# A change to a kernel

A Trainium2 kernel in raw Bass. Each change is traced through the code before it is run; then its result is given, and at the end why.

## The inputs

From the reference program:

~~~python
D_MODEL = 1024
BATCH = 1
SEQ = 2048
DEPTH = 2
DEC_BATCH = 8
DEC_SEQ = 8
PAST_LEN = 16384
PAGE_SIZE = 128
N_EVEN = (DEPTH + 1) // 2
N_ODD = DEPTH // 2
RET_HEADS = 4
RET_DK = 64
RET_DV = 128
RET_CHUNK = 64
RET_ROPE_BASE = 10000.0
RET_Q = RET_HEADS * RET_DK
RET_V = RET_HEADS * RET_DV
RWKV_HEADS = 8
RWKV_N = 64
RWKV_W = RWKV_HEADS * RWKV_N
RWKV_LORA_W = 64
RWKV_LORA_A = 64
RWKV_GN_EPS = 64e-5
SHIFT_W = 3 * RWKV_W + RWKV_LORA_W + RWKV_LORA_A
GDN_HEADS = 8
GDN_DK = 128
GDN_DV = 128
GDN_CONV = 4
GDN_CHUNK = 64
GDN_QK = GDN_HEADS * GDN_DK
GDN_VW = GDN_HEADS * GDN_DV
GDN_QKV = 2 * GDN_QK + GDN_VW
E_IN = 2 * RET_Q + 2 * RET_V + SHIFT_W + RWKV_W
E_MIX = RET_V + RWKV_W
O_IN = GDN_QKV + GDN_VW + 2 * GDN_HEADS
O_MIX = GDN_VW
NORM_EPS = 1e-6
L2_EPS = 1e-12
kernel_name = 'hybrid_retention_rwkv7_gdn_step'
~~~

The reference program's inputs, by name, type and shape:

~~~text
x_prompt: float32 [1, 2048, 1024]
x_sample: float32 [8, 8, 1024]
state_ret: float32 [1, 8, 4, 64, 128]
state_rwkv: float32 [1, 8, 8, 64, 64]
state_shift: float32 [1, 8, 1664]
state_gdn: float32 [1, 8, 8, 128, 128]
state_conv: float32 [1, 8, 3, 3072]
norm_e: float32 [1, 1024]
w_in_e: float32 [1, 1024, 3712]
rwkv_mu: float32 [1, 1664]
rwkv_w0: float32 [1, 512]
rwkv_w2: float32 [1, 64, 512]
rwkv_a0: float32 [1, 512]
rwkv_a2: float32 [1, 64, 512]
rwkv_kk: float32 [1, 512]
rwkv_ka: float32 [1, 512]
rwkv_rk: float32 [1, 8, 64]
rwkv_ln_w: float32 [1, 512]
rwkv_ln_b: float32 [1, 512]
ret_norm_w: float32 [1, 512]
w_out_e: float32 [1, 1024, 1024]
norm_o: float32 [1, 1024]
w_in_o: float32 [1, 1024, 4112]
gdn_conv_w: float32 [1, 4, 3072]
gdn_a_log: float32 [1, 8]
gdn_dt_bias: float32 [1, 8]
gdn_norm_w: float32 [1, 128]
w_out_o: float32 [1, 1024, 1024]
final_norm: float32 [1024]
~~~

## The kernel

This version passes the check below. Parts that the changes do not touch are left out, as marked.

~~~python
import concourse.bass as bass
import numpy as np
from concourse import mybir
from contextlib import ExitStack
F32 = mybir.dt.float32
F32R = mybir.dt.float32r
ALU = mybir.AluOpType
ACT = mybir.ActivationFunctionType
AXX = mybir.AxisListType.X
P = 128
D = 1024
KD = D // P
SEQ, DEC_B, DEC_T = 2048, 8, 8
# ... lines 14 to 23 stand in the diff
W = WH * WN
NSH = (3 * W + 128) // P
E_TOK = 2 * RH * RDK + 2 * RH * RDV + W
GH, GD = 8, 128
NQ = 3 * GH
GCONV = 4
HALO = GCONV - 1
# ... lines 31 to 37 stand in the diff
def end_phase(nc, sems):
# ... lines 39 to 63 stand in the diff
        def sb(n, shape):
# ... lines 65 to 107 stand in the diff
            nc.gpsimd.memset(eps[:], NORM_EPS)
            nc.gpsimd.memset(ident[:], 0.0)
# ... lines 110 to 326 stand in the diff
    return ap.unsqueeze(len(shape)).to_broadcast(shape + [n])
def bc1(ap, n):
    shape = list(ap.shape)
    return ap.unsqueeze(1).to_broadcast([shape[0], n] + shape[1:])
LEVELS = [1 << j for j in range(7)]
def seg_tables(seg):
    t = np.arange(P)
    same = (t[:, None] // seg) == (t[None, :] // seg)
    strict = (same & (t[:, None] < t[None, :])).astype(np.float32)
    incl = (same & (t[:, None] <= t[None, :])).astype(np.float32)
# ... lines 337 to 344 left out
        for half in range(2):
# ... lines 346 to 357 left out
def first_blocks(dve, nc, IL, TT, lev, done):
# ... lines 359 to 361 left out
    nc.vector.tensor_tensor(TT[:, :, 1, :], IL[:], bc1(lev[:, 0:P], 8), ALU.mult).then_inc(done, 1)
LT_COLS = 8 * P
Q = 32
# ... lines 365 to 376 left out
def rotary_table():
    half = RDK // 2
    step = np.arange(half, dtype=np.float32) * (np.float32(1.0) / np.float32(half - 1))
# ... lines 380 to 387 left out
def mix_even_phase(nc, t_in, out):
    ctx = ExitStack()
    sems = []
    with ctx:
        def sb(n, shape):
            return ctx.enter_context(nc.sbuf_tensor(f"me_{n}", shape, F32))
        def sem(n):
            return new_semaphore(nc, sems, f"me_{n}")
        tok = [sb(f"tok{j}", [P, E_TOK]) for j in range(2)]
        sh = [sb(f"sh{j}", [P, NSH, P + 1]) for j in range(2)]
        rot = [sb(f"rot{j}", [P, RDK]) for j in range(2)]
        x_sb = [sb(f"x{j}", [P, D]) for j in range(2)]
# ... lines 400 to 404 left out
        par = sb("par", [P, NSH + 5 * 4])
# ... lines 406 to 408 left out
        ident = lev[:, 7 * P:8 * P]
# ... lines 410 to 426 left out
        ks = sb("ks", [P, RH, RDK])
        att = sb("att", [P, RH, P])
        s_ret = sb("s_ret", [P, 2, 2, RDV])
        xs = sb("xs", [P, NSH, P])
# ... lines 431 to 458 left out
        last = sb("last", [P, NSH])
# ... lines 460 to 472 left out
        s_w = sem("output_weights_loaded")
        s_in = [sem(f"tile{j}_loaded") for j in range(2)]
        s_x = [sem(f"x{j}_loaded") for j in range(2)]
# ... lines 476 to 536 left out
        def _(sp):
            def load_in(j, row):
                for dst, src in ((sh[j][:], t_in["ch_e"][:, :, bass.ds(row + (FRONT - 1), P + 1)]),
                                 (tok[j][:], t_in["tok_e"][bass.ds(row, P), :]), (rot[j][:], t_in["rot"][bass.ds(row, P), :])):
                    sp.dma_start(dst, src).then_inc(s_in[j], 16)
            def load_x(j, row):
                sp.dma_start(x_sb[j][:], t_in["x"][bass.ds(row, P), :]).then_inc(s_x[j], 16)
            def store(t, row):
                t.wait("h_ready")
                sp.dma_start(out["h"][bass.ds(row, P), :], x_sb[t.half][:]).then_inc(E["h_stored"], 16)
            load_in(0, 0)
            for dst, src in ((tab, "tab_e"), (lev, "lev"), (pair, "pair"), (seqs, "seqs"), (par, "par_e"),
                             (rows, "rows_e"), (lora, "lora")):
                sp.dma_start(dst[:], t_in[src]).then_inc(s_c, 16)
# ... lines 551 to 553 left out
            sp.dma_start(w_out[:], t_in["w_out_e"]).then_inc(s_w, 16)
            def step(prev, row):
                for name in ("xs_ready", "gates_ready", "ret_delta_ready"):
                    prev.wait(name)
                load_in(prev.half, row + 2 * P)
                store(prev, row)
                sp.wait_ge(E["h_stored"], prev.n0 * 16)
                load_x(prev.half, row + 2 * P)
# ... lines 562 to 566 left out
            for name in ("xs_ready", "gates_ready", "ret_delta_ready"):
                sp.wait_ge(E[name], PT + 1)
            sp.wait_ge(s_p2c, 4 * PT)
            sp.wait_ge(s_setup2, 1)
            for dst, src in ((tab[:], "tab_s"), (shift_in[:], "shift_s_in"), (srw, "rwkv_s_in"), (sre[1], "ret_s_in1")):
                sp.dma_start(dst, t_in[src]).then_inc(s_smp, 16)
            store(fixed(sp, PT), (PT - 1) * P)
            for half in range(2):
                p0 = 64 * half
                sp.dma_start(out["ret_p"][p0:p0 + 64], s_ret[p0:p0 + 64, :, half, :]).then_inc(s_so, 16)
                sp.dma_start(out["rwkv_p"][p0:p0 + 64], s_wk[p0:p0 + 64, :, half, :]).then_inc(s_so, 16)
            sp.dma_start(out["shift_p"], last[:]).then_inc(s_so, 16)
            sp.wait_ge(E["h_stored"], 16 * PT)
            sp.dma_start(sre[0], t_in["ret_s_in0"]).then_inc(s_smp0, 16)
# ... lines 581 to 588 left out
            sp.wait_ge(E["h_stored"], 16 * NT)
        @block.gpsimd
        def _(pool):
            def mul(o, a, b):
                return nc.gpsimd.tensor_tensor(o, a, b, ALU.mult)
            def prep(t):
# ... lines 595 to 613 left out
                mul(ks[:], qk[:, 4:8, :], bc(T("kdec"), RDK)).then_inc(E["k_scaled"], 1)
# ... lines 615 to 620 left out
                mul(z[:], z[:], bc(par[:, 29:33], P)).then_inc(E["bonus_in"], 1)
# ... lines 622 to 633 left out
            def main(prev, t, nxt):
                if nxt:
                    prep(nxt)
                else:
                    nc.gpsimd.tensor_copy(last[:], sh[1][:, :, P]).then_inc(s_setup2, 1)
# ... lines 639 to 642 left out
            for n in ("rotated", "k_scaled", "q_scaled", "bonus_in", "ret_mixed"):
                pool.sem_inc(E[n], 1)
# ... lines 645 to 648 left out
            pool.wait_ge(s_in[0], (NT + 1) // 2 * N_IN)
# ... lines 650 to 659 left out
        def _(act):
            def A(o, i, f, **kw):
                return nc.scalar.activation(o, i, f, **kw)
            def turned_q_k(t):
# ... lines 664 to 666 left out
                A(qkT[:], heads(bk[0], P), ACT.Copy).then_inc(E["qkT_written"], 1)
            def inputs(t):
# ... lines 669 to 671 left out
                A(tw[64:P, :], xs[64:P, NSH - 1, :], ACT.Copy).then_inc(E["lora_in"], 1)
# ... lines 673 to 708 left out
            def squares(t):
# ... lines 710 to 779 left out
        def _(dve):
# ... lines 781 to 796 left out
            def shift(t):
# ... lines 798 to 805 left out
                last_row, row, new, flat = shift_of(t)
# ... lines 807 to 810 left out
            def shifted(t):
                last_row, row, new, flat = shift_of(t)
# ... lines 813 to 863 left out
            def ret_state(t):
                if not t.sample:
                    t.wait("ret_delta_ready")
                    for b in range(2):
                        for half in range(2):
                            p0 = 64 * half
# ... lines 870 to 877 left out
            def products(t):
                j = t.half
                if not t.sample:
                    t.wait("exps_ready")
                    tt(wk_flat, wk_flat, bc(emid[j][:], 2 * WN), M).then_inc(E["mid_scaled"], 1)
                t.before("y_ready")
                for k in range(4):
                    dve.wait_ge(s_p1, t.four + (k + 1))
                    two = bk[2 + k][:].rearrange("p (h w c) -> p h w c", h=2, w=2)
                    h0 = k // 2 * 4 + k % 2
                    for h in range(2):
                        a = h0 + 2 * h
                        stt(IL[:, a, :], two[:, h, 0, :], n2[j][:, a:a + 1], T("strict"), M, M)
                    tt(G2T[:, h0:h0 + 3:2, :], two[:, :, 1, :], bc1(T("incl"), 2), M).then_inc(s_p1c, 1)
                first_blocks(dve, nc, IL, TT, lev, E["first_T"])
                for k in range(4):
                    dve.wait_ge(s_p2, t.four + (k + 1))
                    h0 = k // 2 * 4 + k % 2
                    tt(MG[:, h0:h0 + 3:2].rearrange("p h w c -> p h (w c)"), heads(bk[(6, 7, 0, 1)[k]], 2 * P),
                       bc1(tab[:, 0:2 * P], 2), M).then_inc(s_p2c, 1)
                dve.drain()
# ... lines 899 to 1139 left out
            def product(t, banks, side, done):
                for k in range(0, 4, 2):
                    for b in (k, k + 1):
                        for h in range(2):
                            p0 = 64 * h
                            last_op = mm(bk[banks[k + h]][:, (b - k) * 256:(b - k + 1) * 256], BK[p0:p0 + 64, side, b, :],
                                         KR[t.half][p0:p0 + 64, b].rearrange("p w c -> p (w c)"))
                            if b > k:
                                last_op.then_inc(done, 1)
            def products(t):
                t.wait("n2_ready")
                t.wait("tok_written")
                t.before("wk_state_new")
                t.wait("o_copied")
                product(t, (2, 3, 4, 5), 0, s_p1)
                if not t.sample:
                    t.wait("ret_state_new")
                t.before("y_copied")
                t.before("u_scaled")
                product(t, (6, 7, 0, 1), 1, s_p2)
                t.wait("first_T")
                pe.wait_ge(s_p1c, t.four + 4)
                for h in range(WH):
                    last_op = turn(bk[2 + h // 4][:, h % 4 * P:(h % 4 + 1) * P], TT[:, h, 1, :])
                last_op.then_inc(E["first_turned"], 1)
                t.wait("T_written")
                pe.wait_ge(s_p2c, t.four + 4)
# ... lines 1167 to 1313 left out
    _, strict, incl = seg_tables(seg)
    same = (t[:, None] // seg == t[None, :] // seg).astype(np.float32)
    return np.concatenate([strict, incl, same - incl, same], 1)
def mix_odd_phase(nc, t_in, out):
    ctx = ExitStack()
    sems = []
    with ctx:
        def sb(n, shape):
            return ctx.enter_context(nc.sbuf_tensor(f"mo_{n}", shape, F32))
        def sem(n):
            return new_semaphore(nc, sems, f"mo_{n}")
        G, H = GH, GH
        CW = P + HALO
        tok = [sb(f"z{j}", [P, D]) for j in range(2)]
# ... lines 1328 to 1332 left out
        ident_sb = sb("ident", [P, P])
        ident = ident_sb[:]
# ... lines 1335 to 1338 left out
        fin = sb("fin", [P, D])
        alog = sb("alog", [P, 2 * H])
        eps = sb("eps", [P, 1])
# ... lines 1342 to 1364 left out
        R = sb("R", [P, H, GD])
        Wv = sb("Wv", [P, H, GD])
        Wd = sb("Wd", [P, H, GD])
        S = sb("S", [P, H, GD])
# ... lines 1369 to 1375 left out
        pieces = [cin1[:, k * D:(k + 1) * D] for k in range(3)] + [h_sb[1][:], tok[1][:]] + [sb("sg", [P, D])[:]] + [a[1][:].rearrange("p h c -> p (h c)") for a in (o1, tokK)]
# ... lines 1377 to 1394 left out
        s_w = sem("output_weights_loaded")
# ... lines 1396 to 1426 left out
        XB, YB = (7, 0), (1, 5)
# ... lines 1428 to 1485 left out
            def step(prev, conv, row):
                sp.wait_ge(s_conv, conv)
                load_in(prev.half, row + 2 * P)
                store(prev, row)
                sp.wait_ge(E["y_stored"], prev.n0 * 16)
                load_late(prev.half, row + 2 * P)
# ... lines 1492 to 1732 left out
        def _(dve):
# ... lines 1734 to 1750 left out
            def taps(t, k, which):
# ... lines 1752 to 1756 left out
                for tap in which:
                    for b in range(8 * k, 8 * k + 8):
                        src, dst = window(t, b, tap)
# ... lines 1760 to 1763 left out
            def silu(t, k):
                dve.wait_ge(s_th, t.three + (k + 1))
                part = c[:, 8 * k:8 * k + 8, :]
# ... lines 1767 to 1785 left out
            def products(t):
                s_ = scales[t.half]
                t.wait("decays_masked")
                for k in range(4):
                    dve.wait_ge(s_p, t.four + (k + 1))
                    two = bk[PB[k]][:].rearrange("p (h w c) -> p h w c", h=2, w=2)
                    tt(AT[:, 2 * k:2 * k + 2, :], two[:, :, 0, :], ED[:, 2 * k:2 * k + 2, :], M)
                    for h in range(2):
                        a = 2 * k + h
                        last_op = stt(IL[:, a, :], two[:, h, 1, :], s_.nbR2[:, a:a + 1], EDs[:, a, :], M, M)
                    last_op.then_inc(s_pc, 1)
                dve.drain()
                for g in range(4):
                    at = slice(g * Q, (g + 1) * Q)
                    tt(ILc[at], IL[at, :, at], bc1(blocks[at, 5, :], H), AD)
                dve.drain()
                tt(TA[:, :, 1, :], ILc[:], bc1(blocks[:, 0, :], H), M)
                dve.drain()
                nc.vector.transpose(TA[:, :, 0, :], TA[:, :, 1, :]).then_inc(E["first_T"], 1)
                if t.sample:
                    for q in range(2):
                        dve.wait_ge(s_ks, q + 1)
                        nc.vector.memset(gmq[:, 4 * q:4 * q + 4, :, NS:P], 0.0)
                        nc.vector.tensor_copy(gmq[:, 4 * q:4 * q + 4, :, 0:NS], bk[3 + q][:].rearrange("p (h w c) -> p h w c", h=4, w=2)).then_inc(s_ksc, 1)
                t.wait("ks_ready")
                t.wait("values_scaled")
                for h in range(H):
                    last_op = stt(R[:, h, :], bk[KB[h // 4]][:, h % 4 * P:(h % 4 + 1) * P], s_.negc[:, h:h + 1], tokV[:, h, :], M, AD)
                last_op.then_inc(E["rhs_ready"], 1)
# ... lines 1815 to 1827 left out
            def diagonals(t):
                for g in range(4):
                    at = slice(g * Q, (g + 1) * Q)
# ... lines 1831 to 1839 left out
            def gates(t):
                gf = gate[:].rearrange("p h c -> p (h c)")
                t.wait("gates_tanh")
                stt(gf, gf, 1.0, tok[t.half][:], AD, M).then_inc(E["gates_ready"], 1)
# ... lines 1844 to 1873 left out
            def final_norm(t):
# ... lines 1875 to 1878 left out
                stt(hj[:], hj[:], fs[:, 2:3], fin[:], M, M).then_inc(E["y_ready"], 1)
# ... lines 1880 to 1960 left out
            dve.sem_inc(s_pro, 1)
# ... lines 1962 to 1973 left out
            dve.sem_inc(s_pro, 1)
            for n in ("gs_ready", "gates_ready", "sums_read", "scales_ready", "first_T", "diagonals_copied", "rhs_ready", "w_ready", "wd_ready", "o_summed",
                      "state_new", "stats_ready", "mixed", "h_ready", "y_ready"):
                dve.sem_inc(E[n], 1)
            dve.wait_ge(s_pro, 6)
            dve.sem_inc(s_pro, 1)
# ... lines 1980 to 1996 left out
        def _(pe):
# ... lines 1998 to 2021 left out
            def products(t):
                t.wait("keys_written")
                t.wait("sums_read")
                t.before("o_summed")
                for k in range(4):
                    for h in (2 * k, 2 * k + 1):
                        last_op = mm(bk[PB[k]][:, h % 2 * 256:(h % 2 + 1) * 256], c[:, 8 + h, :], c[:, h:h + 9:8, :])
                    last_op.then_inc(s_p, 1)
                t.wait("values_written")
                if t.sample:
                    pe.wait_ge(s_smp, 16 * H)
                    for h in range(H):
                        for q in range(DEC_B):
                            o = bk[3 + h // 4][:, h % 4 * P:(h % 4 + 1) * P].rearrange("p (w c) -> p w c", w=2)
                            last_op = mm(o[:, :, 8 * q:8 * q + 8], sg[h][:, q, :], c[:, h:h + 9:8, 8 * q:8 * q + 8])
                        if h % 4 == 3:
                            last_op.then_inc(s_ks, 1)
                    pe.wait_ge(s_ksc, 2)
                else:
                    t.before("state_new")
                for which, base, name in ((1, KB, "ks_ready"), (0, QB, "qs_ready")):
                    for h in range(H):
                        o = bk[base[h // 4]][:, h % 4 * P:(h % 4 + 1) * P]
                        if t.sample:
                            last_op = mm(o, gmq[:, h, which, :], ident)
                        else:
                            last_op = mm(o, c[:, 8 * which + h, :], S[:, h, :])
                    last_op.then_inc(E[name], 1)
                t.wait("first_T")
                pe.wait_ge(s_pc, t.four + 4)
            def quarter(g):
                return slice(g * Q, (g + 1) * Q)
            def level_X(t, k, b):
                if b == 2 * Q:
                    t.wait("diagonals_copied")
                for q in range(2):
# ... lines 2058 to 2061 left out
                    pe.sem_inc(s_pass, 1)
                    for h in range(4 * q, 4 * q + 4):
                        e = h % 4
                        if b < Q:
                            for g in range(4):
                                at = quarter(g)
                                last_op = mm(bk[XB[q]][at, e * Q:(e + 1) * Q], ILc[at, h, :], TA[at, h, 0, :])
                        elif b == Q:
                            for g in (0, 2):
                                at, to = quarter(g), quarter(g + 1)
# ... lines 2072 to 2075 left out
            def level_T(t, k, b):
                for q in range(2):
                    pe.wait_ge(s_pxc[q], t.lv + (k + 1))
                    pe.sem_inc(s_pass, 1)
                    for h in range(4 * q, 4 * q + 4):
                        e = h % 4
                        if b < Q:
                            for g in range(4):
                                at = quarter(g)
                                mm(bk[YB[q]][at, e * 2 * Q:e * 2 * Q + Q], TA[at, h, 1, :], XA[at, h, :])
                            for g in range(4):
                                at = quarter(g)
                                last_op = mm(bk[YB[q]][at, e * 2 * Q + Q:(e + 1) * 2 * Q], XA[at, h, :], TA[at, h, 1, :])
                        elif b == Q:
                            cols = slice(e * Q, (e + 1) * Q)
# ... lines 2091 to 2101 left out
            def project(t, quarter):
                q, first = quarter // 2, quarter % 2 * (KD // 2)
                if quarter == 0:
                    t.wait("mixT_written")
                    pe.wait_ge(s_w, 16)
# ... lines 2107 to 2160 left out
            for n in ("diff_ready", "sums_ready", "keys_turned", "values_turned", "ks_ready", "qs_ready", "u_ready", "o_ready",
                      "state_delta_ready", "mix_turned", "projected"):
                pe.sem_inc(E[n], 1)
# ... lines 2164 to 2166 left out
            WP = PT * H
            gp_, gs_ = gall[:, 0:PT, 1, :], gall[:, PT, 1, :]
            for k, at in enumerate((P, 2 * P, 3 * P)):
                mm(bk[k][:, 0:WP], tp[:, at:at + P], gp_)
                mm(bk[k][:, WP:WP + H], tsm[:, at:at + P], gs_)
            last_op = mm(bk[3][:, 0:H * DEC_B], tp[:, 3 * P:4 * P], gseq[:].rearrange("p h q -> p (h q)"))
            last_op.then_inc(s_pro, 1)
            run(pe, prep, main, tail)
            for h in range(H):
                pe.wait_ge(s_m, h + 1)
                if h >= 2:
                    pe.wait_ge(s_mc, h - 1)
                for q in range(2):
                    values = Xq[h % 2][:, 4 * q:4 * q + 4, :].rearrange("p q v -> p (q v)")
# ... lines 2181 to 2201 stand in the diff
    def row(v):
        return np.broadcast_to(v[None], (P, v.shape[-1]))
    x = np.zeros((ROWS, D), np.float32)
    x[:SEQ] = a["x_prompt"][0]
    x[SEQ:SEQ + NS] = a["x_sample"].reshape(NS, D)
    we, wo = a["w_in_e"][0], a["w_in_o"][0]
    c0 = 2 * RH * RDK + 2 * RH * RDV
# ... lines 2209 to 2218 stand in the diff
        lora=np.concatenate([a["rwkv_w2"][0], a["rwkv_a2"][0]], 0),
        rwkv_s_in=a["state_rwkv"][0].transpose(1, 3, 0, 2).reshape(4, P, DEC_B, WN).transpose(1, 0, 2, 3),
        ret_s_in0=rs[0], ret_s_in1=rs[1],
        shift_s_in=a["state_shift"][0].reshape(DEC_B, NSH, P).transpose(2, 1, 0),
        cw=a["gdn_conv_w"][0].reshape(GCONV, NQ, P).transpose(2, 0, 1),
        gw=row(a["gdn_norm_w"][0]), alog=row(np.concatenate([a["gdn_a_log"][0], a["gdn_dt_bias"][0]])),
        conv_s_in=a["state_conv"][0].reshape(DEC_B, HALO, NQ, P).transpose(3, 2, 0, 1),
        gdn_s_in=a["state_gdn"][0].transpose(2, 1, 0, 3),
        tab_e=even_tables(P), tab_s=even_tables(DEC_T), tab_op=odd_tables(P), tab_os=odd_tables(DEC_T),
        lev=level_tables(), blocks=block_tables(), ident=np.eye(P, dtype=np.float32), pair=pair_table(), seqs=seq_table(), rot=rotary_table())
SCRATCH = dict(tok_e=(COLS, E_TOK), ch_e=(P, NSH, FRONT + COLS), tok_o=(COLS, O_TOK), ch_o=(P, NQ, FRONT + COLS), h=(ROWS, D))
OUTS = dict(y=(COLS, D), ret_p=(P, 2, RDV), rwkv_p=(P, 4, WN), shift_p=(P, NSH), gdn_p=(P, GH, GD), conv_p=(P, NQ, HALO),
            ret_s0=(P, DEC_B, RDV), ret_s1=(P, DEC_B, RDV), rwkv_s=(P, 4, DEC_B, WN), shift_s=(P, NSH, DEC_B),
            gdn_s=(P, GH, DEC_B, GD), conv_s=(P, NQ, DEC_B, HALO))
def kernel(**inputs):
# ... lines 2234 to 2237 left out
    t_in = {k[3:]: nc.dram_tensor(k, v.shape, F32, kind="ExternalInput").ap() for k, v in arrays.items()}
    t_in.update({k: nc.dram_tensor(f"scratch_{k}", s, F32, kind="Internal").ap() for k, s in SCRATCH.items()})
    out = {k: nc.dram_tensor(f"out_{k}", s, F32, kind="ExternalOutput").ap() for k, s in OUTS.items()}
# ... lines 2241 to 2256 left out
~~~

## The check

Each version is built for the chip and then run in the instruction-level simulator with its race detector on. The run must end, and the outputs must be finite and agree with the reference within bounds. A version can fail by a data race, a semaphore race, a deadlock, NaN or inf, wrong values, a read of memory that it has not written, or a refusal by the build. The simulator fills memory that was never written with NaN and refuses most reads of bytes that still belong to an earlier tile.

## Change 1, to the kernel above

~~~diff
--- before.py
+++ after.py
@@ -14,10 +14,8 @@
 NS = DEC_B * DEC_T
 PT = SEQ // P
 NT = PT + 1
-MAC = 2
-NM = PT // MAC
-ROWS = (NM + 1) * MAC * P
 COLS = NT * P
+ROWS = COLS
 NORM_EPS, L2_EPS, GN_EPS = 1e-6, 1e-12, 64e-5
 RH, RDK, RDV = 4, 64, 128
 WH, WN = 8, 64
@@ -31,7 +29,6 @@
 FRONT = 8
 O_TOK = GH * GD + 2 * GH
 PAST = 16384
-RAW = 3
 def new_semaphore(nc, sems, name):
     sems.append(nc.alloc_semaphore(name))
     return sems[-1]
@@ -39,25 +36,21 @@
     nc.all_engine_barrier()
     nc.clear_and_free_semaphores(sems)
     nc.all_engine_barrier()
-def split(nc, hi, lo, src):
-    nc.vector.tensor_copy(hi.bitcast(F32R), src)
-    nc.vector.drain()
-    return nc.vector.tensor_tensor(lo.bitcast(F32R), src, hi, ALU.subtract)
-def project_phase(nc, name, x, norm_row, w_in, tok_cols, ch_groups, tok_out, ch_out, first_block, zero_rows=None):
-    ch_blocks = sum(ch_groups)
-    cols = tok_cols + ch_blocks * P
-    wide = tok_cols // D * D
-    rest = tok_cols - wide
-    R = 2
-    N = MAC * P
-    def groups(subs):
-        out = [("tok", s, c) for c in range(0, wide, D) for s in range(subs)]
-        if rest:
-            out.append(("rest", subs, wide))
-        return out + [("ch", sum(ch_groups[:g]), n) for g, n in enumerate(ch_groups)]
-    G = len(groups(MAC))
-    USES = G // R
-    assert USES * R == G and N == 256
+U = 256
+XT = NT * P
+NCH = 5
+CHN = 424
+def units_of(tok_cols, ch_blocks):
+    n_tok = tok_cols // U
+    tok = [(i * (tok_cols // n_tok), tok_cols // n_tok) for i in range(n_tok)]
+    return tok, [(tok_cols + b * P, min(2, ch_blocks - b) * P) for b in range(0, ch_blocks, 2)]
+def project_phase(nc, name, x, norm_row, w_in, tok_cols, ch_blocks, tok_out, ch_out):
+    tok_units, ch_units = units_of(tok_cols, ch_blocks)
+    units = tok_units + ch_units
+    n_tok, n_units = len(tok_units), len(units)
+    UW = max(n for _, n in units)
+    HK = KD // 2
+    EARLY, BUFS, RAW, SLOTS, STAGES, XB = 2, 2, 3, 6, 4, 3
     ctx = ExitStack()
     sems = []
     with ctx:
@@ -65,43 +58,58 @@
             return ctx.enter_context(nc.sbuf_tensor(f"{name}_{n}", shape, F32))
         def sem(n):
             return new_semaphore(nc, sems, f"{name}_{n}")
-        w_hi = sb("w_hi", [P, KD, cols])
-        w_lo = sb("w_lo", [P, KD, cols])
-        raw = [sb(f"raw{j}", [P, KD // 2, 512]) for j in range(RAW)]
-        norm_sb = sb("norm", [P, KD])
+        xnT_hi = sb("xnT_hi", [P, KD, XT])
+        xnT_lo = sb("xnT_lo", [P, KD, XT])
+        w_hi = [sb(f"w_hi{j}", [P, KD, UW]) for j in range(BUFS)]
+        w_lo = [sb(f"w_lo{j}", [P, KD, UW]) for j in range(BUFS)]
+        raw = [sb(f"raw{j}", [P, HK, UW]) for j in range(RAW)]
+        norm_sb = sb("norm", [P, D])
         ident = sb("ident", [P, P])
         eps = sb("eps", [P, 1])
-        x_sb = sb("x", [P, D])
+        x_sb = [sb(f"x{j}", [P, D]) for j in range(XB)]
         squares = ctx.enter_context(nc.sbuf_tensor(f"{name}_squares", [P, D], mybir.dt.bfloat16))
-        stat = [sb(f"stat{j}", [P, 4]) for j in range(2)]
-        xnT = [[sb(f"xnT_{part}{j}", [P, KD, MAC * P]) for part in ("hi", "lo")] for j in range(2)]
-        zero = sb("zero", [P, NQ * FRONT])
-        stage = [sb(f"stage{j}", [P, 2, 512]) for j in range(R)]
-        slot = [ctx.enter_context(nc.psum_tensor(f"{name}_ps{j}", [P, 2, 512], F32)) for j in range(R)]
+        stat = [sb(f"stat{j}", [P, 4]) for j in range(XB)]
+        tail_cols = FRONT + COLS - (FRONT + NCH * CHN)
+        zero = sb("zero", [P, tail_cols])
+        stage = [sb(f"stage{j}", [P, CHN]) for j in range(STAGES)]
+        slot = [ctx.enter_context(nc.psum_tensor(f"{name}_ps{j}", [P, 512], F32)) for j in range(SLOTS)]
         turned = ctx.enter_context(nc.psum_tensor(f"{name}_turned", [P, KD, P], F32))
-        n_w = (cols + 511) // 512
-        pieces = [(c, k) for c in range(n_w) for k in (0, KD // 2)]
         s_w = [sem(f"raw{j}_loaded") for j in range(RAW)]
-        s_ws = sem("w_split")
-        s_hi = sem("first_weights_rounded")
+        s_wh = sem("weights_rounded")
+        s_ws = sem("weights_split")
+        s_unit = sem("unit_done")
         s_norm = sem("norm_loaded")
-        s_x = sem("x_loaded")
+        s_x = [sem(f"x{j}_loaded") for j in range(XB)]
         s_rt = sem("root_taken")
         s_xn = sem("xn_ready")
-        s_tr = sem("xn_transposed")
-        s_tc = sem("xnT_written")
-        s_full = [sem(f"slot{j}_full") for j in range(R)]
-        s_ca = [sem(f"slot{j}_copied_by_act") for j in range(R)]
-        s_cv = [sem(f"slot{j}_copied_by_dve") for j in range(R)]
-        s_st = [sem(f"slot{j}_stored") for j in range(R)]
+        s_tr = sem("xn_turned")
+        s_xh = sem("xn_rounded")
+        s_xs = sem("xn_split")
+        s_full = [sem(f"slots_full_for_{e}") for e in ("act", "dve")]
+        s_ev = [sem(f"slots_copied_by_{e}") for e in ("act", "dve")]
+        s_st = [sem(f"stage{j}_stored") for j in range(STAGES)]
         s_id = sem("ident_ready")
         s_zero = sem("zeros_ready")
         s_zst = sem("zeros_stored")
         block = ctx.enter_context(nc.Block())
-        early = 2 if wide else 1
-        def behind(s):
-            return (s + 1) * G // MAC - 2
-        n_zero = bool(ch_blocks) + (0 if zero_rows is None else (ROWS - NT * P) // P * (D // P))
+        def products():
+            for t in range(NT):
+                for u in range(EARLY):
+                    yield u, ("tok", t)
+            for u in range(EARLY, n_tok):
+                for t in range(NT):
+                    yield u, ("tok", t)
+            for u in range(n_tok, n_units):
+                for b in range(units[u][1] // P):
+                    for c in range(NCH):
+                        yield u, ("ch", b, c)
+        ORDER = list(enumerate(products()))
+        LAST_OF = {u: n for n, (u, _) in ORDER}
+        SPLIT_AT = {LAST_OF[u - BUFS] + 1: u for u in range(BUFS, n_units)}
+        def halves(u):
+            return [(half, slice(half * HK, half * HK + HK)) for half in range(2)]
+        def width(what, u):
+            return units[u][1] if what[0] == "tok" else CHN
         @block.gpsimd
         def _(pool):
             nc.gpsimd.memset(zero[:], 0.0).then_inc(s_zero, 1)
@@ -110,217 +118,160 @@
             pool.drain()
             nc.gpsimd.affine_select(out=ident[:], in_=ident[:], compare_op=ALU.not_equal, fill=1.0, base=0,
                                     pattern=[[-1, P]], channel_multiplier=1).then_inc(s_id, 1)
-            for n, (c, k) in enumerate(pieces):
-                if n >= RAW:
-                    pool.wait_ge(s_ws, n - RAW + 1)
-                a, b = c * 512, min(cols, c * 512 + 512)
-                pool.dma_start(raw[n % RAW][:, :, 0:b - a], w_in[:, k:k + KD // 2, a:b]).then_inc(s_w[n % RAW], 16)
+            for u, (c, n) in enumerate(units):
+                for half in range(2):
+                    r = 2 * u + half
+                    at = KD * c + half * HK * n
+                    if r >= RAW:
+                        pool.wait_ge(s_ws, r - RAW + 1)
+                    pool.dma_start(raw[r % RAW][:, :, 0:n],
+                                   w_in[:, at:at + HK * n].rearrange("p (k n) -> p k n", k=HK)).then_inc(s_w[r % RAW], 16)
         @block.sync
         def _(sp):
-            for j in range(R):
-                sp.sem_inc(s_st[j], 16)
-            for t in range(MAC):
-                if t:
-                    sp.wait_ge(s_tr, t + 1)
-                sp.dma_start(x_sb[:], x[t * P:(t + 1) * P, :]).then_inc(s_x, 16)
-                if t == 0:
-                    sp.dma_start(norm_sb[:], norm_row).then_inc(s_norm, 16)
+            def load_x(t):
+                sp.dma_start(x_sb[t % XB][:], x[t * P:(t + 1) * P, :]).then_inc(s_x[t % XB], 16)
+            load_x(0)
+            sp.dma_start(norm_sb[:], norm_row).then_inc(s_norm, 16)
+            for t in range(1, XB):
+                load_x(t)
             sp.wait_ge(s_zero, 1)
-            if ch_blocks:
-                sp.dma_start(ch_out[:, first_block:first_block + ch_blocks, 0:FRONT],
-                             zero[:, 0:ch_blocks * FRONT].rearrange("p (b o) -> p b o", o=FRONT)).then_inc(s_zst, 16)
-            if zero_rows is not None:
-                for r in range(NT * P, ROWS, P):
-                    for c in range(0, D, P):
-                        sp.dma_start(zero_rows[r:r + P, c:c + P], zero[:, 0:P]).then_inc(s_zst, 16)
-            def step(m, subs, next_subs):
-                for g, (kind, a, b) in enumerate(groups(subs)):
-                    for s in range(next_subs):
-                        if g == (0 if s == 0 else behind(s - 1) + 1):
-                            sp.wait_ge(s_tr, m * MAC + (MAC + s + 1))
-                            sp.dma_start(x_sb[:], x[bass.ds((m * MAC + (MAC + s)) * P, P), :]).then_inc(s_x, 16)
-                    j = g % R
-                    use = m * USES + (g // R + 2)
-                    sp.wait_ge(s_ca[j], use)
-                    sp.wait_ge(s_cv[j], use)
-                    if kind == "tok":
-                        sp.dma_start(tok_out[bass.ds((m * MAC + a) * P, P), b:b + D],
-                                     stage[j][:].rearrange("p a c -> p (a c)")).then_inc(s_st[j], 16)
-                    elif kind == "rest":
-                        sp.dma_start(tok_out[bass.ds(m * MAC * P, a * P), b:b + rest].rearrange("(s p) c -> p s c", p=P),
-                                     stage[j][:, 0, 0:a * rest].rearrange("p (s c) -> p s c", s=a)).then_inc(s_st[j], 16)
-                    else:
-                        sp.dma_start(ch_out[:, first_block + a:first_block + a + b, bass.ds(m * (MAC * P) + FRONT, subs * P)],
-                                     stage[j][:].rearrange("p a (b n) -> p (a b) n", n=N)[:, 0:b, 0:subs * P]).then_inc(s_st[j], 16)
-            with sp.Fori(0, NM // 2) as i:
-                for half in range(2):
-                    step(2 * i + half, MAC, MAC)
-            step(NM, 1, 0)
-            for j in range(R):
-                last = len(range(j, len(groups(1)), R))
-                sp.wait_ge(s_st[j], 16 * (NM * USES + last + 1))
+            n_zero = 0
+            for b in range(ch_blocks):
+                sp.dma_start(ch_out[:, b, 0:FRONT], zero[:, 0:FRONT]).then_inc(s_zst, 16)
+                sp.dma_start(ch_out[:, b, FRONT + NCH * CHN:], zero[:]).then_inc(s_zst, 16)
+                n_zero += 2
+            for n, (u, what) in ORDER:
+                if u == 0 and what[1] + XB < NT:
+                    sp.wait_ge(s_tr, what[1] + 1)
+                    load_x(what[1] + XB)
+                j = n % STAGES
+                sp.wait_ge(s_ev[n % 2], n // 2 + 1)
+                c, w = units[u][0], width(what, u)
+                if what[0] == "tok":
+                    dst = tok_out[what[1] * P:(what[1] + 1) * P, c:c + w]
+                else:
+                    b = (c - tok_cols) // P + what[1]
+                    dst = ch_out[:, b, FRONT + what[2] * CHN:FRONT + (what[2] + 1) * CHN]
+                sp.dma_start(dst, stage[j][:, 0:w]).then_inc(s_st[j], 16)
+            for j in range(STAGES):
+                sp.wait_ge(s_st[j], 16 * len(range(j, len(ORDER), STAGES)))
             if n_zero:
                 sp.wait_ge(s_zst, 16 * n_zero)
-        def copy_half(eng, copy, done, second, m, subs, g, what):
-            kind, a, b = what
-            j = g % R
-            use = m * USES + (g // R + 1)
-            eng.wait_ge(s_full[j], use)
-            eng.wait_ge(s_st[j], 16 * use)
-            if kind == "tok" or (kind == "ch" and b == 4):
-                src, dst = slot[j][:, second, :], stage[j][:, second, :]
-            else:
-                n = b * N if kind == "ch" else a * rest
-                p0 = second * (P // 2)
-                src, dst = slot[j][p0:p0 + P // 2, 0, 0:n], stage[j][p0:p0 + P // 2, 0, 0:n]
-            copy(dst, src).then_inc(done[j], 1)
-        def tile_behind(g, next_subs):
-            return next((s for s in range(next_subs) if behind(s) == g), None)
+        def evacuate(eng, copy, e, n, u, what):
+            j = n % STAGES
+            w = width(what, u)
+            eng.wait_ge(s_full[e], n // 2 + 1)
+            if n >= STAGES:
+                eng.wait_ge(s_st[j], 16 * (n // STAGES))
+            copy(stage[j][:, 0:w], slot[n % SLOTS][:, 0:w]).then_inc(s_ev[e], 1)
         @block.scalar
         def _(act):
-            def norm(m, s):
-                act.wait_ge(s_x, m * (16 * MAC) + 16 * (s + 1))
-                act.wait_ge(s_xn, m * MAC + (s + 1))
-                nc.scalar.activation(squares[:], x_sb[:], ACT.Square,
-                                     accum_out=stat[s % 2][:, 0:1])
+            def root(t):
+                s = stat[t % XB]
+                act.wait_ge(s_x[t % XB], 16 * (t // XB + 1))
+                if t >= XB:
+                    act.wait_ge(s_xn, t - XB + 1)
+                nc.scalar.activation(squares[:], x_sb[t % XB][:], ACT.Square, accum_out=s[:, 0:1])
                 act.drain()
-                nc.scalar.activation(stat[s % 2][:, 1:2], stat[s % 2][:, 0:1], ACT.Sqrt, scale=1.0 / D,
-                                     bias=eps[:]).then_inc(s_rt, 1)
-            def step(m, subs, next_subs):
-                for g, what in enumerate(groups(subs)):
-                    s = tile_behind(g, next_subs)
-                    if s is not None:
-                        norm(m + 1, s)
-                    copy_half(act, lambda o, i: nc.scalar.activation(o, i, ACT.Copy), s_ca, 0, m, subs, g, what)
-            for j in range(R):
-                act.sem_inc(s_ca[j], 1)
+                nc.scalar.activation(s[:, 1:2], s[:, 0:1], ACT.Sqrt, scale=1.0 / D, bias=eps[:]).then_inc(s_rt, 1)
+            def round_x(t):
+                act.wait_ge(s_tr, t + 1)
+                nc.scalar.activation(xnT_hi[:, :, t * P:(t + 1) * P].bitcast(F32R), turned[:], ACT.Copy).then_inc(s_xh, 1)
+            def round_weights(u):
+                if u >= BUFS:
+                    act.wait_ge(s_unit, u - BUFS + 1)
+                for half, ks in halves(u):
+                    n = units[u][1]
+                    r = 2 * u + half
+                    act.wait_ge(s_w[r % RAW], 16 * (r // RAW + 1))
+                    nc.scalar.activation(w_hi[u % BUFS][:, ks, 0:n].bitcast(F32R), raw[r % RAW][:, :, 0:n],
+                                         ACT.Copy).then_inc(s_wh, 1)
             act.wait_ge(s_id, 1)
-            for s in range(MAC):
-                norm(0, s)
-                if s < early:
-                    act.wait_ge(s_norm, 16)
-                    for half in range(2):
-                        n = 2 * s + half
-                        act.wait_ge(s_w[n % RAW], 16 * (n // RAW + 1))
-                        a, b = s * 512, min(cols, s * 512 + 512)
-                        for k in range(KD // 2):
-                            q = half * (KD // 2) + k
-                            last_op = nc.scalar.activation(w_hi[:, q, a:b].bitcast(F32R), raw[n % RAW][:, k, 0:b - a],
-                                                           ACT.Copy, scale=norm_sb[:, q:q + 1])
-                        last_op.then_inc(s_hi, 1)
-            with act.Fori(0, NM // 2) as i:
-                for half in range(2):
-                    step(2 * i + half, MAC, MAC)
-            step(NM, 1, 0)
+            root(0)
+            round_weights(0)
+            round_x(0)
+            root(1)
+            round_weights(1)
+            for n, (u, what) in ORDER:
+                if u == 0 and what[1] + 1 < NT:
+                    round_x(what[1] + 1)
+                    if what[1] + 2 < NT:
+                        root(what[1] + 2)
+                if n in SPLIT_AT:
+                    round_weights(SPLIT_AT[n])
+                if n % 2 == 0:
+                    evacuate(act, lambda o, i: nc.scalar.activation(o, i, ACT.Copy), 0, n, u, what)
         @block.vector
         def _(dve):
-            def write_xnT(m, s, par):
-                dve.wait_ge(s_tr, m * MAC + (s + 2))
-                hi, lo = (part[:, :, s * P:(s + 1) * P] for part in xnT[par])
-                split(nc, hi, lo, turned[:]).then_inc(s_tc, 1)
-            def norm(m, s):
-                dve.wait_ge(s_rt, m * MAC + (s + 1))
-                nc.vector.reciprocal(stat[s % 2][:, 2:3], stat[s % 2][:, 1:2])
-                dve.drain()
-                nc.vector.tensor_scalar(x_sb[:], x_sb[:], stat[s % 2][:, 2:3], None, ALU.mult, ALU.bypass).then_inc(s_xn, 1)
-            def split_weights(c):
-                for half in range(2):
-                    n = 2 * c + half
-                    dve.wait_ge(s_w[n % RAW], 16 * (n // RAW + 1))
-                    a, b = c * 512, min(cols, c * 512 + 512)
-                    src = raw[n % RAW]
-                    if c < early:
-                        dve.wait_ge(s_hi, n + 1)
-                    else:
-                        for k in range(KD // 2):
-                            r = half * (KD // 2) + k
-                            nc.vector.tensor_scalar(w_hi[:, r, a:b].bitcast(F32R), src[:, k, 0:b - a], norm_sb[:, r:r + 1],
-                                                    None, ALU.mult, ALU.bypass)
-                        dve.drain()
-                    for k in range(KD // 2):
-                        r = half * (KD // 2) + k
-                        last_op = nc.vector.scalar_tensor_tensor(
-                            out=w_lo[:, r, a:b].bitcast(F32R), in0=src[:, k, 0:b - a], scalar=norm_sb[:, r:r + 1],
-                            in1=w_hi[:, r, a:b], op0=ALU.mult, op1=ALU.subtract)
-                    last_op.then_inc(s_ws, 1)
-            def step(m, par, subs, next_subs, split_from=None):
-                for g, what in enumerate(groups(subs)):
-                    s = tile_behind(g, next_subs)
-                    if s is not None:
-                        norm(m + 1, s)
-                    copy_half(dve, nc.vector.tensor_copy, s_cv, 1, m, subs, g, what)
-                    if split_from is not None and split_from + g < n_w:
-                        split_weights(split_from + g)
-                    if s is not None:
-                        write_xnT(m + 1, s, 1 - par)
-            dve.sem_inc(s_tc, 1)
-            dve.sem_inc(s_xn, 1)
-            for j in range(R):
-                dve.sem_inc(s_cv[j], 1)
+            def scale_x(t):
+                s, xt = stat[t % XB], x_sb[t % XB]
+                dve.wait_ge(s_rt, t + 1)
+                nc.vector.reciprocal(s[:, 2:3], s[:, 1:2])
+                dve.drain()
+                nc.vector.scalar_tensor_tensor(out=xt[:], in0=xt[:], scalar=s[:, 2:3], in1=norm_sb[:],
+                                               op0=ALU.mult, op1=ALU.mult).then_inc(s_xn, 1)
+            def split_x(t):
+                at = slice(t * P, (t + 1) * P)
+                dve.wait_ge(s_xh, t + 1)
+                nc.vector.tensor_tensor(xnT_lo[:, :, at].bitcast(F32R), turned[:], xnT_hi[:, :, at],
+                                        ALU.subtract).then_inc(s_xs, 1)
+            def split_weights(u):
+                for half, ks in halves(u):
+                    n = units[u][1]
+                    r = 2 * u + half
+                    dve.wait_ge(s_wh, r + 1)
+                    nc.vector.tensor_tensor(w_lo[u % BUFS][:, ks, 0:n].bitcast(F32R), raw[r % RAW][:, :, 0:n],
+                                            w_hi[u % BUFS][:, ks, 0:n], ALU.subtract).then_inc(s_ws, 1)
             dve.wait_ge(s_norm, 16)
-            for s in range(MAC):
-                norm(0, s)
-                write_xnT(0, s, 0)
-                if s < early:
-                    split_weights(s)
-            step(0, 0, MAC, MAC, early)
-            step(1, 1, MAC, MAC)
-            with dve.Fori(1, NM // 2) as i:
-                for half in range(2):
-                    step(2 * i + half, half, MAC, MAC)
-            step(NM, 0, 1, 0)
+            scale_x(0)
+            split_weights(0)
+            split_x(0)
+            scale_x(1)
+            split_weights(1)
+            for n, (u, what) in ORDER:
+                if u == 0 and what[1] + 1 < NT:
+                    split_x(what[1] + 1)
+                    if what[1] + 2 < NT:
+                        scale_x(what[1] + 2)
+                if n in SPLIT_AT:
+                    split_weights(SPLIT_AT[n])
+                if n % 2 == 1:
+                    evacuate(dve, nc.vector.tensor_copy, 1, n, u, what)
         @block.tensor
         def _(pe):
-            def transpose_tile(m, s):
-                t = m * MAC + (s + 1)
+            def transpose_tile(t):
                 pe.wait_ge(s_xn, t + 1)
-                pe.wait_ge(s_tc, t)
+                if t:
+                    pe.wait_ge(s_xs, t)
                 for k in range(KD):
-                    last = nc.tensor.transpose(turned[:, k, :], x_sb[:, k * P:(k + 1) * P], ident[:])
+                    last = nc.tensor.transpose(turned[:, k, :], x_sb[t % XB][:, k * P:(k + 1) * P], ident[:])
                 last.then_inc(s_tr, 1)
-            def product(out, x_of, w_of, c1, x_left):
-                pe.wait_ge(s_ws, 2 * ((c1 - 1) // 512 + 1))
-                for n, (xp, wp) in enumerate(((0, 0), (0, 1), (1, 0))):
+            def product(n, u, what):
+                out = slot[n % SLOTS][:, 0:width(what, u)]
+                if n >= SLOTS:
+                    pe.wait_ge(s_ev[n % 2], n // 2 + 1 - SLOTS // 2)
+                pe.wait_ge(s_ws, 2 * u + 2)
+                if what[0] == "tok":
+                    pe.wait_ge(s_xs, what[1] + 1)
+                for i, (xs, ws) in enumerate(((xnT_hi, w_hi), (xnT_hi, w_lo), (xnT_lo, w_hi))):
                     for k in range(KD):
-                        xs, ws = x_of(xp, k).bitcast(F32R), w_of(wp, k).bitcast(F32R)
-                        l, r = (xs, ws) if x_left else (ws, xs)
-                        last = nc.tensor.matmul(out, l, r, start=(n == 0 and k == 0), stop=(n == 2 and k == KD - 1))
-                return last
-            def step(m, par, subs, next_subs):
-                pe.wait_ge(s_tc, m * MAC + (MAC + 1))
-                x_parts, w_parts = xnT[par], (w_hi, w_lo)
-                for g, (kind, a, b) in enumerate(groups(subs)):
-                    j = g % R
-                    use = m * USES + (g // R + 1)
-                    pe.wait_ge(s_ca[j], use)
-                    pe.wait_ge(s_cv[j], use)
-                    if kind == "tok":
-                        for h in range(2):
-                            c = b + h * 512
-                            last = product(slot[j][:, h, :], lambda p, k: x_parts[p][:, k, a * P:(a + 1) * P],
-                                           lambda p, k: w_parts[p][:, k, c:c + 512], c + 512, True)
-                    elif kind == "rest":
-                        for s in range(a):
-                            last = product(slot[j][:, 0, s * rest:(s + 1) * rest],
-                                           lambda p, k: x_parts[p][:, k, s * P:(s + 1) * P],
-                                           lambda p, k: w_parts[p][:, k, b:b + rest], b + rest, True)
-                    else:
-                        for h in range(b):
-                            c = tok_cols + (a + h) * P
-                            last = product(slot[j][:, h // 2, h % 2 * N:(h % 2 + 1) * N], lambda p, k: x_parts[p][:, k, :],
-                                           lambda p, k: w_parts[p][:, k, c:c + P], c + P, False)
-                    last.then_inc(s_full[j], 1)
-                    s = tile_behind(g, next_subs)
-                    if s is not None:
-                        transpose_tile(m + 1, s)
-            pe.sem_inc(s_tr, 1)
+                        if what[0] == "tok":
+                            left = xs[:, k, what[1] * P:(what[1] + 1) * P]
+                            right = ws[u % BUFS][:, k, 0:units[u][1]]
+                        else:
+                            left = ws[u % BUFS][:, k, what[1] * P:(what[1] + 1) * P]
+                            right = xs[:, k, what[2] * CHN:(what[2] + 1) * CHN]
+                        last = nc.tensor.matmul(out, left.bitcast(F32R), right.bitcast(F32R),
+                                                start=(i == 0 and k == 0), stop=(i == 2 and k == KD - 1))
+                last.then_inc(s_full[n % 2], 1)
+                if n == LAST_OF[u]:
+                    pe.sem_inc(s_unit, 1)
             pe.wait_ge(s_id, 1)
-            for s in range(MAC):
-                transpose_tile(0, s)
-            with pe.Fori(0, NM // 2) as i:
-                for half in range(2):
-                    step(2 * i + half, half, MAC, MAC)
-            step(NM, 0, 1, 0)
+            transpose_tile(0)
+            for n, (u, what) in ORDER:
+                if u == 0 and what[1] + 1 < NT:
+                    transpose_tile(what[1] + 1)
+                product(n, u, what)
     end_phase(nc, sems)
 def bc(ap, n):
     shape = list(ap.shape)
@@ -2181,21 +2132,16 @@
                     last_op = mm(bk[1 + q + 2 * (h % 2)][:], tokK[0][:, h, :], values)
                 last_op.then_inc(s_mu, 1)
     end_phase(nc, sems)
-def project_even(nc, x, norm, w, tok_out, ch_out, zero_rows):
-    project_phase(nc, "pe0", x, norm, w[:, :, 0:E_TOK], E_TOK, (), tok_out, ch_out, 0, zero_rows)
-    project_phase(nc, "pe1", x, norm, w[:, :, E_TOK:], 0, (1, 4, 4, 4), tok_out, ch_out, 0)
-def project_odd(nc, x, norm, w, tok_out, ch_out):
-    first = (4, 2, 2)
-    cut = O_TOK + sum(first) * P
-    project_phase(nc, "po0", x, norm, w[:, :, 0:cut], O_TOK, first, tok_out, ch_out, 0)
-    project_phase(nc, "po1", x, norm, w[:, :, cut:], 0, (4, 4, 4, 4), tok_out, ch_out, sum(first))
 def build(nc, t_in, out):
-    project_even(nc, t_in["x"], t_in["norm_e"], t_in["w_in_e"], t_in["tok_e"], t_in["ch_e"], t_in["h"])
+    project_phase(nc, "pe", t_in["x"], t_in["norm_e"], t_in["w_in_e"], E_TOK, NSH, t_in["tok_e"], t_in["ch_e"])
     mix_even_phase(nc, t_in, dict(out, h=t_in["h"]))
-    project_odd(nc, t_in["h"], t_in["norm_o"], t_in["w_in_o"], t_in["tok_o"], t_in["ch_o"])
+    project_phase(nc, "po", t_in["h"], t_in["norm_o"], t_in["w_in_o"], O_TOK, NQ, t_in["tok_o"], t_in["ch_o"])
     mix_odd_phase(nc, t_in, out)
 def k_major(w):
     return w.reshape(-1, P, w.shape[-1]).transpose(1, 0, 2)
+def unit_major(w, tok_cols):
+    tok, ch = units_of(tok_cols, (w.shape[1] - tok_cols) // P)
+    return np.concatenate([k_major(w[:, c:c + n]).reshape(P, -1) for c, n in tok + ch], 1)
 def host_layout(a):
     def per_channel(v):
         return v.reshape(-1, P).T
@@ -2209,10 +2155,10 @@
     rs = a["state_ret"][0].transpose(1, 2, 0, 3).reshape(2, P, DEC_B, RDV)
     return dict(
         x=x,
-        w_in_e=k_major(np.concatenate([we[:, :c0], we[:, c0 + NSH * P:], we[:, c0:c0 + NSH * P]], 1)),
-        w_in_o=k_major(np.concatenate([wo[:, NQ * P:], wo[:, :NQ * P]], 1)),
+        w_in_e=unit_major(np.concatenate([we[:, :c0], we[:, c0 + NSH * P:], we[:, c0:c0 + NSH * P]], 1), E_TOK),
+        w_in_o=unit_major(np.concatenate([wo[:, NQ * P:], wo[:, :NQ * P]], 1), O_TOK),
         w_out_e=k_major(a["w_out_e"][0]), w_out_o=k_major(a["w_out_o"][0]),
-        norm_e=per_channel(a["norm_e"][0]), norm_o=per_channel(a["norm_o"][0]), fin=row(a["final_norm"]),
+        norm_e=row(a["norm_e"][0]), norm_o=row(a["norm_o"][0]), fin=row(a["final_norm"]),
         par_e=np.concatenate([per_channel(a[n][0].reshape(-1)) for n in
                               ("rwkv_mu", "rwkv_w0", "rwkv_a0", "rwkv_ka", "rwkv_kk", "rwkv_rk")], 1),
         rows_e=row(np.concatenate([a["ret_norm_w"][0], a["rwkv_ln_w"][0], a["rwkv_ln_b"][0]])),
~~~

### Trace

1. The diff, hunk by hunk.
   - Constants: `ROWS = COLS` = 17·128 = 2176. `MAC`, `NM`, the global `RAW` and `split` go.
   - `project_phase`: the normalised x of all 17 tiles stays in `xnT_hi/lo`. Weights stream by unit through `w_hi/w_lo[2]` and `raw[3]`. There are six one-bank slots, four stages and three x buffers, with new semaphores including `s_unit`.
   - Pool: unit loads. SP: x loads, zeros, stores. ACT: roots, rounding of x and weights, even evacuations. DVE: scaling, splits, odd evacuations. PE: transposes, products, `pe.sem_inc(s_unit, 1)`.
   - `build` uses one phase per projection, `unit_major` lays out the weights, and the norms become rows.

2. Shapes. Even: `E_TOK` = 2048, so 8 token units of 256; `NSH` = 13, so 7 channel units, the last of 128. Odd: 1040//256 = 4 units of 260, then 12 channel units. `at = KD * c + half * HK * n` matches `unit_major`, since earlier units hold KD·c columns. Channel chunks cover 5·424 = 2120 ≥ 2112 real columns. The remaining 2176 − 2120 = 56 equal `tail_cols`, and `zero` writes them along with the first 8. All of `ch_out` is written.

3. Space, odd phase, bytes per partition: xnT 2·69632 = 139264; weights 4·8320 = 33280; raw 3·4160 = 12480; norm 4096; x 12288; stage 6784; squares 2048; ident 512; zero 224; eps and stat at most 128. The total is 211104 against about 208 KiB (224 KiB less the 16 KiB scratch). It fits by about 1,700. PSUM takes 6 + 2 = 8 banks. Products are 260 or 424 fp32 wide, inside one bank.

4. Row bounds. Does `load_x(prev.half, row + 2 * P)` overrun the shorter x? The same `row + 2 * P` indexes `tok_e`, which has `COLS` = 2176 rows, so x now has the same bound. `h` has 17 tiles, and `E["h_stored"]` is awaited to 16·NT, so every row has its store. Any other uses of removed names would lie in lines left out.

5. x path. `load_x(t+3)` follows `s_tr >= t+1`, after Square, in-place scale and transpose of tile t. `root(3)` waits `s_xn >= 1` before reusing `stat[0]`. ACT reads `turned` after `s_tr`; DVE reads it after `s_xh`; PE overwrites it after `s_xs >= t`. No two engines meet in its banks. The in-place scale has the drain before its scalar is read. `split_x` takes only one PSUM input, which VectorE allows.

6. Slots, first and later trips. Product 6 waits `s_ev[0] >= 1`, the copy of product 0; product 39 waits `s_ev[1] >= 17`, the copy of 33 (33//2+1 = 17). Stage n waits `s_st[j] >= 16*(n//4)`, every earlier store of that stage. Each `s_x`, `s_w` and `s_st` has one outstanding use before the next wait, so no partial counts mix. These close.

7. Could start-up lock? r = 3 needs `s_ws >= 1`, supplied by DVE's unit-0 split before ACT finishes unit 1. At n = 0, PE's tile-1 transpose needs `s_xn` 2 and `s_xs` 1, both issued before DVE's loop. `root(3)` at n = 2 needs `load_x(3)`, which SP issues at n = 0. At n = 34, r = 7 needs `s_ws >= 5`, given by DVE's split of unit 2 at n = 33. No cycle appears.

8. Reuse of weight buffers. `LAST_OF[0]` = 32, `LAST_OF[1]` = 33, so `SPLIT_AT` maps 33 to unit 2 and 34 to unit 3. ACT waits `act.wait_ge(s_unit, u - BUFS + 1)`, then writes `w_hi[u % BUFS]`. What does that wait establish? The increment is `pe.sem_inc(s_unit, 1)`, a separate instruction after the matmuls; `last.then_inc` carries only `s_full[n % 2]`. The Trainium skill's PSUM page says a semaphore increment on a trailing sequencer instruction fires once earlier work is dispatched, not completed; a standalone barrier needs a drain. There is no `pe.drain()` here.

9. Does another wait close it? Unit 2 over unit 0: product 32 is even, so ACT has passed `s_full[0] >= 17` in `evacuate` for 32, attached to product 32's last matmul. That closes `w_hi[0]` for unit 2. Unit 3 over unit 1: product 33 is odd and evacuated by DVE. ACT at n = 34 has seen only `s_full[0]` up to product 32. `s_unit >= 2` comes from the trailing increment.

10. Could the raw waits carry it? r = 6 requires pool's `s_ws >= 4`, satisfied by unit 1's split at start-up. r = 7 requires `s_ws >= 5`, from DVE's unit 2 split, which DVE issues before `evacuate` 33. Neither follows product 33's completion. The last eight matmuls of product 33 are `(xnT_lo, w_hi)`, reading `w_hi[1]` columns that `round_weights(3)` overwrites. So only the trailing increment stands between that read and the write. It repeats in the even phase at product 67 for unit 5.

11. `w_lo[1]` is safer: DVE has evacuated 33 through `s_full[1] >= 17` before `split_weights(3)` at n = 34. `w_lo[0]` follows ACT's `s_wh`, hence product 32.

12. Values: the norm moves from weights to x, the same product in exact arithmetic. Channel columns 2120 to 2175 become zero, beyond the 2112 real tokens. Nothing printed makes a real output depend on them.

13. Weighing. Space, counts and start-up close. The opening found is ACT's write of `w_hi[1]` against PE's last reads, ordered only by an increment that does not mean completion. If the detector takes `pe.sem_inc` as following the matmuls, the version passes; by the stated hardware rule, a data race in SBUF is the likelier first report.

Verdict before the run: it fails with a data race (chance of passing: 45 in 100).

### Result

The version failed with a data race.

~~~text
RaceCondition: Single-core race (core 0)
WRITE(pe_w_hi1) without proper synchronization with prior op READ(pe_w_hi1) which is PE instruction #945, but this WRITE is only synchronized with PE instructions through #928.
Prior Instruction I-2617 :  PE Matmult out=[dt.float32@pe_ps3_set:[[512, 128], [1, 256]]] in=[dt.float32r@pe_w_hi1_set:[[2048, 128], [1, 256]], dt.float32r@pe_xnT_lo_set+2048:[[17408, 128], [1, 128]]] start_tensor_calc=False stop_tensor_calc=False tile_size=(128, 128) tile_position=(0, 0) 
Current Instruction I-767 : ACT Activation wait:S[pe_raw0_loaded]>=48 out=[dt.float32r@pe_w_hi1_set:[[2048, 128], [1, 1024]]] in=[dt.float32@pe_raw0_set:[[1024, 128], [1, 1024]], 0, 1, 0] func=ActivationFunctionType.Copy  update:S[pe_weights_rounded]++1
~~~

## Trying a fix

Steps 8 to 10 found it. I-767 waits for 48, so r = 6, unit 3. READ #945, `xnT_lo` at 2048, is product 33's 17th matmul; #928 ends product 32. ACT must wait for `s_full` of the last reader, whose increment sits on a matmul; `s_unit` then goes.

~~~diff
--- before.py
+++ after.py
@@ -78,5 +78,4 @@
         s_wh = sem("weights_rounded")
         s_ws = sem("weights_split")
-        s_unit = sem("unit_done")
         s_norm = sem("norm_loaded")
         s_x = [sem(f"x{j}_loaded") for j in range(XB)]
@@ -180,5 +179,6 @@
             def round_weights(u):
                 if u >= BUFS:
-                    act.wait_ge(s_unit, u - BUFS + 1)
+                    read = LAST_OF[u - BUFS]
+                    act.wait_ge(s_full[read % 2], read // 2 + 1)
                 for half, ks in halves(u):
                     n = units[u][1]
@@ -265,6 +265,4 @@
                                                 start=(i == 0 and k == 0), stop=(i == 2 and k == KD - 1))
                 last.then_inc(s_full[n % 2], 1)
-                if n == LAST_OF[u]:
-                    pe.sem_inc(s_unit, 1)
             pe.wait_ge(s_id, 1)
             transpose_tile(0)
~~~

For unit 3 ACT now waits for `s_full[1] >= 17`, product 33's own completion; other units follow the same formula, odd phase included. Later increments come after the counted ones on PE, so the shared semaphore should not race. The awaited product always precedes the split point and needs no later ACT work, so no cycle appears. DVE's `w_lo` writes follow through `s_wh`. The main risk is a second fault hidden in the rewritten phase or left-out lines. Chance of passing: 85 in 100.

The patched version passed the check.

The run confirms that ordering ACT's write after product 33's own completion closes the race, and that no second fault stopped the check in either projection phase; the patched version was not run on a chip. The patch cures the fault. ACT still waits for the same last product of unit `u - BUFS`, so no intended overlap is given up, and the streaming of weights stays. The printed lines show no other place to mend.

## Why change 1 failed

The deciding rule is in the Trainium skill's PSUM page: a semaphore increment on a sequencer-only instruction can fire once earlier work is dispatched, before it completes, while one attached to a matmul fires on that matmul's completion. The simulator's detector applies the same rule.

Before the change all columns of `w_hi` and `w_lo` stayed resident and each was written once, so no weight write had to wait for PE's reads. By that page a chip could overwrite weights still being read, so it is exposed too; not run.

The trace in hindsight. Steps 8 to 10 decided it, and they hold.

The result settles step 13's doubt: the detector does not take `pe.sem_inc` as following the matmuls. The failing version stopped in the even phase, so its odd phase was not run; the patched version passed with the space, start-up and slot counts unchanged. Step 4's bound on `row + 2 * P` leans on loop limits in left-out lines.

To carry over. Where a change frees a buffer that an engine reads by a separate `sem_inc` after the reading instructions, look for a wait on an increment that means completion, such as one attached to the last reading instruction (on PE, to that matmul or a later one), or one on or after a drain behind it. Check it for each parity when evacuation alternates between engines.
